# A change to a kernel

A Trainium2 kernel in raw Bass. Each change is traced through the code before it is run; then its result is given, and at the end why.

## The inputs

From the reference program:

~~~python
D_MODEL = 1024
BATCH = 1
SEQ = 1024
DEPTH = 1
MEM_LEN = 256
EPS = 1e-6
GM_GROUPS = 8
GM_GROUP_DIM = D_MODEL // GM_GROUPS
GM_WIDTH = GM_GROUPS * GM_GROUP_DIM
GM_CHUNK = 128
SSD_INNER = 2 * D_MODEL
SSD_HEAD_DIM = 64
SSD_HEADS = SSD_INNER // SSD_HEAD_DIM
SSD_GROUPS = 4
SSD_HPG = SSD_HEADS // SSD_GROUPS
SSD_STATE = 128
SSD_CONV = 4
SSD_CHUNK = 128
SSD_XBC = SSD_INNER + 2 * SSD_GROUPS * SSD_STATE
X_HEADS = 4
X_HEAD_DIM = D_MODEL // X_HEADS
FFN_DIM = 2816
FFN_CONV = 3
N_BRANCH = 2
IN_SIZES = (GM_WIDTH, GM_WIDTH, SSD_INNER, SSD_XBC, SSD_HEADS, D_MODEL, D_MODEL)
IN_COLS = sum(IN_SIZES)
kernel_name = "hybrid_gmlp_ssd_memxattn_convffn"
~~~

The reference program's inputs, by name, type and shape:

~~~text
x: float32 [1, 1024, 1024]
mem: float32 [1, 256, 1024]
norm_pre_mix: float32 [1, 1024]
norm_post_mix: float32 [1, 1024]
norm_pre_mem: float32 [1, 1024]
norm_mem_kv: float32 [1, 1024]
norm_post_mem: float32 [1, 1024]
norm_pre_ffn: float32 [1, 1024]
norm_post_ffn: float32 [1, 1024]
w_in: float32 [1, 1024, 9248]
gm_v_norm: float32 [1, 1024]
gm_w_s: float32 [1, 8, 128, 128]
gm_b_s: float32 [1, 8, 128]
ssd_conv_w: float32 [1, 4, 3072]
ssd_conv_b: float32 [1, 3072]
ssd_dt_bias: float32 [1, 32]
ssd_a_log: float32 [1, 32]
ssd_d: float32 [1, 32]
ssd_norm: float32 [1, 2048]
w_branch_a: float32 [1, 1024, 1024]
w_branch_b: float32 [1, 2048, 1024]
w_out: float32 [1, 1024, 1024]
xa_w_q: float32 [1, 1024, 1024]
xa_w_kv: float32 [1, 1024, 2048]
xa_w_o: float32 [1, 1024, 1024]
ffn_w_up: float32 [1, 1024, 5632]
ffn_conv_w: float32 [1, 3, 5632]
ffn_conv_b: float32 [1, 5632]
ffn_w_down: float32 [1, 2816, 1024]
~~~

## The kernel

This version passes the check below. Parts that the changes do not touch are left out, as marked.

~~~python
import concourse.bass as bass
from concourse import mybir
from contextlib import ExitStack
F32 = mybir.dt.float32
F32R = mybir.dt.float32r
ALU = mybir.AluOpType
ACT = mybir.ActivationFunctionType
AX = mybir.AxisListType
P = 128
SEQ = 1024
DM = 1024
KT = DM // P
NT = SEQ // P
HALF = 512
MEM = 256
# ... lines 16 to 19 left out
XG = HPG * HD // P
# ... lines 21 to 25 left out
FFN_TILES = 22
FFN_CONV = 3
FFN_STEPS = FFN_TILES // 2
XH = 4
XHD = 256
SSD_TILES = 16
# ... lines 32 to 45 stand in the diff
NORM_TILES = [8, 2, 8, 8]
NORM_T0 = [0, 8, 10, 18]
NORM_H0 = [0, 8, 9, 17]
NORM_G0 = [0, 16, 24, 40]
PRE_X, PRE_MEM_TOK, PRE_MEM, PRE_FFN = range(4)
def trunk(nc, a, out):
    ctx = ExitStack()
# ... lines 53 to 56 left out
    with ctx:
        def sb(name, shape, dt=F32, c=ctx):
            return c.enter_context(nc.sbuf_tensor(name, shape, dt))
        def sem(name):
            return ctx.enter_context(nc.semaphore(name))
        act_hi = sb("act_hi", [P, KT, SEQ], F32R)
        act_lo = sb("act_lo", [P, KT, SEQ], F32R)
        w_raw = sb("w_raw", [P, 2, 1024])
        w_hi = sb("w_hi", [P, 2, 1024], F32R)
        w_lo = sb("w_lo", [P, 2, 1024], F32R)
        ident = sb("ident", [P, P])
        tri = sb("tri", [P, P])
        after = sb("after", [P, P])
# ... lines 70 to 136 left out
        ssd.close()
        base.close()
        mixp = ExitStack()
        r2 = sb("r2", [P, NT, DM], c=mixp)
        r1 = sb("r1", [P, NT, DM], c=mixp)
        bs_bc = sb("bs_bc", [P, 8, P], c=mixp)
        junk2 = sb("junk2", [P, DM], c=mixp)
        y_in = sb("y_in", [P, 3, 4 * HALF], c=mixp)
        gate_in = sb("gate_in", [P, 3, SEQ], c=mixp)
        g_tmp = sb("g_tmp", [P, 2, HALF], c=mixp)
        mixp.close()
# ... lines 148 to 160 stand in the diff
        junk3 = sb("junk3", [P, DM], c=memp)
        bank_junk3 = sb("bank_junk3", [P, HALF], c=memp)
        memp.close()
        att = ExitStack()
        q_t = sb("q_t", [P, 2, SEQ], c=att)
        prob = sb("prob", [P, NT, MEM], c=att)
# ... lines 167 to 171 left out
        att.close()
        post2 = ExitStack()
        post_gain2 = sb("post_gain2", [P, DM], c=post2)
        junk4 = sb("junk4", [P, DM], c=post2)
# ... lines 176 to 190 left out
        bank = [ctx.enter_context(nc.psum_tensor(f"bank{i}", [P, HALF], F32)) for i in range(8)]
        w_in = [sem(f"w_in{i}") for i in range(2)]
        w_hi_done = sem("w_hi_done")
        w_split = sem("w_split")
        w_begun = sem("w_begun")
        sp_held = sem("sp_held")
        held = sem("held")
        masks = sem("masks")
        x_in = [sem(f"x_in{i}") for i in range(4)]
        rows_in, dt_cp, ws_in, dt_in = sem("rows_in"), sem("dt_cp"), sem("ws_in"), sem("dt_in")
        c_tr, c_ev = sem("c_tr"), sem("c_ev")
        n_sq, n_var, n_rt, n_xs = sem("n_sq"), sem("n_var"), sem("n_rt"), sem("n_xs")
        n_xa = sem("n_xa")
        n_tr, n_hi, n_lo = sem("n_tr"), sem("n_hi"), sem("n_lo")
        dt_w, dt_mm, dt_dve, dt_act, dt_cum, dt_exp = [sem(f"dt_{n}") for n in ("w", "mm", "dve", "act", "cum", "exp")]
        z_mm, z_ev, t_mm, t_ev, cv, sl, xt, xe = [sem(n) for n in ("z_mm", "z_ev", "t_mm", "t_ev", "cv", "sl", "xt", "xe")]
        g_mm, g_ev = sem("g_mm"), sem("g_ev")
        g_st = [sem(f"g_st{i}") for i in range(2)]
        y_st = sem("y_st")
        gc = sem("group_consts")
        xd_s, sk, rh, seg, ex, cb, sc, xdd_s = [sem(n) for n in ("xd_done", "skip_done", "rh", "seg", "ex", "cb", "sc", "xdd_done")]
        yd, yo, st, pv, yy, sq, ysv, ysr, ys, yt, ye = [sem(n) for n in ("yd", "yo", "st", "pv", "yy", "sq", "ysv", "ysr", "ys", "yt", "ye")]
        v_mm, v_ev, v_sq, v_var, v_rt, v_sc = [sem(n) for n in ("v_mm", "v_ev", "v_sq", "v_var", "v_rt", "v_sc")]
        gate_ld = [sem(f"gate_ld{i}") for i in range(3)]
        m_mm, m_ev, b_cp = [sem(n) for n in ("m_mm", "m_ev", "b_cp")]
        bs_in = sem("bs_in")
        b_mm, b_ev, b_hi, b_lo = [sem(n) for n in ("b_mm", "b_ev", "b_hi", "b_lo")]
        y_ld = [sem(f"y_ld{i}") for i in range(3)]
# ... lines 219 to 224 stand in the diff
        out_st = sem("out_st")
        o_xp = sem("o_xp")
        NORMS = (PRE_MEM, PRE_FFN)
        FIRST_ORDER = (0, 2, 1, 3)
        LEAD = 1
# ... lines 230 to 232 left out
        def yth(g, k):
            return g * NT + (k + Y_LEAD)
        LAST = GROUPS - 1
        GC = 9
        def y_half(h):
# ... lines 238 to 273 stand in the diff
                    if ready and t % 4 == 0:
# ... lines 275 to 281 stand in the diff
        SPLITS += [(p, kt, h * HALF, HALF) for p in (1, 2, 3) for h in range(2) for kt in range(KT)]
        def splits_done(p, h, kt):
            return kt + 1 if p == 0 else 8 + 16 * (p - 1) + 8 * h + kt + 1
        def split_source(k):
            p, kt, c0, n = SPLITS[k]
# ... lines 287 to 291 left out
            if p == 2:
                return r2[:, c0 // P:c0 // P + 4, kt * P:(kt + 1) * P]
# ... lines 294 to 300 left out
        def _(sp):
# ... lines 302 to 308 left out
            def load(i, slot, src, dst=None):
                if not (isinstance(i, int) and i < 2):
                    sp.wait_ge(w_split, i - 1)
                if not isinstance(i, int):
                    sp.sem_inc(sp_held, 1)
                sp.dma_start(w_raw[:, slot, :] if dst is None else dst, src).then_inc(w_in[slot], 16)
            def channel_tile(w, col):
                return w[:, bass.ds(col, P)].rearrange("(k p) c -> p k c", p=P)
            def token_tile(w, part, col):
                return w[2 * part * P:2 * (part + 1) * P, bass.ds(col, HALF)].rearrange("(k p) c -> p k c", p=P)
            def raw(slot, k):
                return w_raw[:, slot, :].rearrange("p (k c) -> p k c", k=k)
# ... lines 321 to 325 left out
            def ssd_loads(g, start=0):
                for j in range(start, SSD_TILES):
                    i = g * SSD_TILES + j
                    if j < 4:
                        load(i, j % 2, token_tile(win, j, Z_OFF + g * HALF), raw(j % 2, 2))
                    else:
                        load(i, j % 2, channel_tile(win, ssd_cols(g)[j - 4]), raw(j % 2, KT))
# ... lines 333 to 340 stand in the diff
                for j in range(8):
                    load(i0 + j, j % 2, channel_tile(w, j * P), raw(j % 2, KT))
# ... lines 343 to 353 stand in the diff
            def up_loads(i, step, pair):
                col = step * 2 * P + pair * P
                load(i, 0, channel_tile(up, col), raw(0, KT))
                load(i + 1, 1, channel_tile(up, col + FFN_TILES * P), raw(1, KT))
            def down_loads(i, step):
                rows_v = down[bass.ds(step * 2 * P, 2 * P), :].rearrange("(k p) c -> p k c", p=P)
                for n in range(2):
                    load(i + n, n, rows_v[:, :, n * HALF:(n + 1) * HALF], raw(n, 2))
# ... lines 362 to 381 left out
        def _(pool):
# ... lines 383 to 394 left out
            def split(i, slot, loads):
                pool.wait_ge(w_begun, i + LEAD)
                pool.wait_ge(w_in[slot], loads * 16)
                if not isinstance(i, int):
                    pool.sem_inc(held, 1)
                nc.gpsimd.tensor_scalar(w_hi[:, slot, :], w_raw[:, slot, :], 1.0, 1.0, ALU.mult, ALU.mult).then_inc(w_hi_done, 1)
                pool.wait_ge(w_hi_done, i + 1)
                nc.gpsimd.tensor_tensor(w_lo[:, slot, :], w_raw[:, slot, :], w_hi[:, slot, :].bitcast(F32),
                                        ALU.subtract).then_inc(w_split, 1)
# ... lines 404 to 436 left out
            for t in range(POOL_ADDS):
                pool.wait_ge(o_y, 1 + t + 1)
                nc.gpsimd.tensor_tensor(r1[:, t, :], r1[:, t, :], r2[:, t, :], ALU.add).then_inc(o_xp, 1)
        @block.tensor
        def _(pe):
            pe.sem_inc(yd, LEAD)
            pe.sem_inc(w_begun, LEAD)
# ... lines 444 to 448 left out
            def norm_transposes(u, src, free=None, halves=None):
                tiles = NORM_TILES[u]
                per = min(4, tiles)
                for h in range(tiles // per) if halves is None else halves:
                    if u < PRE_MEM:
                        pe.wait_ge(n_xs, NORM_T0[u] + per * (h + 1))
                    else:
                        pe.wait_ge(n_xs, NORM_T0[PRE_MEM] + 4 * (u - PRE_MEM) + 2 * (h + 1))
                        pe.wait_ge(n_xa, 4 * (u - PRE_MEM) + 2 * (h + 1))
                    for kt in range(KT):
                        q = h * KT + kt
                        if q >= 8 or q >= 4 and u == PRE_MEM_TOK:
                            pe.wait_ge(n_lo, NORM_G0[u] + q - 3)
                        elif free:
                            free(q)
                        for i in range(per):
                            m = nc.tensor.transpose(bank[norm_bank(u, q)][:, i * P:(i + 1) * P],
                                                    src[:, h * per + i, kt * P:(kt + 1) * P], ident[:, :])
                        m.then_inc(n_tr, 1)
            for h in range(2):
                norm_transposes(PRE_X, x_tok, lambda q: pe.wait_ge(c_ev, 4), [h])
# ... lines 470 to 512 left out
            def gate_half(g, q):
                j = 10 + q // 2
                if q % 2 == 0:
                    pe.wait_ge(w_split, g * SSD_TILES + (j + 1))
# ... lines 517 to 520 left out
                channels_half(j % 2, q % 2, q % 2, q % 2 == 0).then_inc(g_mm, 1)
            def to_tokens(g, idx):
                pe.wait_ge(sl, nth(g, 6, idx + 1))
                for h in range(2):
                    q = 2 * idx + h
                    pe.wait_ge(xe, nth(g, 10, max(0, q - 3)))
                    for i in range(4):
                        c = 4 * h + i
                        src = b_t if idx == XG else conv
                        m = nc.tensor.transpose(bank[4 + q % 4][:, i * P:(i + 1) * P], src[:, c * P:(c + 1) * P], ident[:, :])
                    m.then_inc(xt, 1)
            def ssd_group(g):
                def z_free(t):
                    pe.wait_ge(ye, yth(g, t + 1) - NT)
                for part in range(4):
                    pe.wait_ge(w_split, g * SSD_TILES + (part + 1))
                    tokens_tile(part % 2, part, z_mm, free=z_free)
                for idx in range(6):
                    pe.wait_ge(w_split, g * SSD_TILES + (4 + idx + 1))
                    for h in range(2):
# ... lines 541 to 545 left out
                        channels_half(idx % 2, h, b, h == 0).then_inc(t_mm, 1)
# ... lines 547 to 581 left out
            for n in range(2):
# ... lines 583 to 587 left out
                for part in range(4):
                    pe.wait_ge(w_split, W_V + 4 * n + part + 1)
                    tokens_tile(part % 2, part, v_mm, free=v_free)
            def mix(g):
                for h in range(2):
                    q = 2 * g + h
                    if q >= 4:
                        pe.wait_ge(m_ev, 2 * (q - 4) + 1)
# ... lines 596 to 600 left out
            def branch_tile(part, j, i):
                pe.wait_ge(w_split, W_BRANCH + i + 1)
                for h in range(2):
                    r = 16 * part + 2 * j + h
                    if r < 4:
                        pe.wait_ge(v_ev, 8 + r + 1)
                    elif r < 20:
                        pe.wait_ge(b_cp, r - 3)
                    else:
                        pe.wait_ge(b_ev, 2 * (r - 4 - 16) + 1)
                    def ready(kt, part=part, h=h):
                        if j == 0 and (part or h == 0):
                            pe.wait_ge(b_lo, splits_done(part, h, kt))
                    channels_half(i % 2, h, r % 4, h == 0, before=ready).then_inc(b_mm, 1)
                    if part == 0 and r >= 8:
                        if r == 8:
                            pe.wait_ge(v_sc, 8)
                        mix(r - 8)
# ... lines 619 to 636 stand in the diff
                    def free(t, n=n):
                        if n:
                            pe.wait_ge(o_ev, 16 * u + t + 1)
                            pe.wait_ge(o_sq, 16 * u + t + 1)
                        else:
                            free0(t)
                    def ready(kt, h, n=n):
                        if n == 0 and u == 0:
                            pe.wait_ge(b_lo, splits_done(3, h, kt))
                        elif n == 0 and h == 0:
                            pe.wait_ge(s_lo, kt + 1)
                    for part in range(4 - 2 * n):
                        pe.wait_ge(w_split, i0 + 4 * n + part + 1)
                        tokens_tile(part % 2, part, o_mm, free=free, ready=ready)
                pe.wait_ge(w_split, i0 + 7)
                for t in range(NT + OUT_LAG):
                    if t < NT:
                        m = tokens_block(0, 2, t, t, begins=t == 0)
                        if t == NT - 1:
                            m.then_inc(w_begun, 1)
                    if t == OUT_LAG:
                        pe.wait_ge(w_split, i0 + 8)
                    if t >= OUT_LAG:
                        tokens_block(1, 3, t - OUT_LAG, t - OUT_LAG).then_inc(o_mm, 1)
            def mix_banks(t):
# ... lines 662 to 691 stand in the diff
                    b = 4 + t // 2
                    if h and t % 2 == 0:
                        pe.wait_ge(p_ev, 4 * (h - 1) + t // 2 + 1)
                    for d in range(2):
                        m = nc.tensor.matmul(bank[b][:, (t % 2) * MEM:(t % 2 + 1) * MEM], q_t[:, d, t * P:(t + 1) * P],
                                             k_t[:, 2 * h + d, :], start=d == 0, stop=d == 1)
                    if t % 2:
                        m.then_inc(s_mm, 1)
                if h + 1 < XH:
                    queries(h + 1)
# ... lines 702 to 709 left out
                for q in range(4):
                    d, half = q // 2, q % 2
# ... lines 712 to 715 left out
            out_product(1, W_O, lambda t: pe.wait_ge(p_ev, 16) if t >= 4 else pe.wait_ge(q_ev, 16))
            norm_transposes(PRE_FFN, r2, banks_read(1), [0])
            def first_products():
                for half in range(2):
                    if half:
                        norm_transposes(PRE_FFN, r2, halves=[1])
                    for w in range(2):
                        pe.wait_ge(w_split, W_FFN + (w + 1))
                        def ready(kt, half=half, w=w):
                            if w == 0:
                                pe.wait_ge(n_lo, NORM_G0[PRE_FFN] + 8 * half + kt + 1)
                        channels_half(w, half, 2 * w + half, half == w, before=ready).then_inc(f_mm, 1)
            def up_products(i, u):
                for w in range(2):
                    pe.wait_ge(w_split, i + (w + 1))
                    for half in range(2):
                        b = 2 * w + half
                        if isinstance(u, int) and u == 1:
                            pe.wait_ge(f_ev, FIRST_ORDER.index(b) + 1)
                        else:
                            pe.wait_ge(f_ev, u * 4 + (b - 3))
                        channels_half(w, half, b, half == 0).then_inc(f_mm, 1)
            def down_block(step, r, n, t, f0, begins=False):
                pe.wait_ge(d_ad, step * 16 + (r + 1))
                for k in range(2):
                    fh, fl = (x[:, f0 + k, t * P:(t + 1) * P] for x in (f_hi, f_lo))
                    wh, wl = (w[:, n, k * HALF:(k + 1) * HALF] for w in (w_hi, w_lo))
                    for j, (x, w) in enumerate(((fh, wh), (fh, wl), (fl, wh))):
                        m = nc.tensor.matmul(bank[4 + r % 4][:, :], x, w, start=k == 0 and j == 0,
                                             stop=k == 1 and j == 2)
                        if begins and k == 0 and j == 0:
                            m.then_inc(w_begun, 1)
                m.then_inc(d_mm, 1)
            def down_products(i, step):
                pe.wait_ge(f_l, step * 2 + 2)
                for n in range(2):
                    pe.wait_ge(w_split, i + (n + 1))
# ... lines 753 to 766 left out
            for r, (n, t) in enumerate(LAST_ORDER):
                if t == 0:
                    pe.wait_ge(w_split, W_LAST + 7 + n)
                down_block(last, r, n, t, 2, r == 0)
        @block.scalar
        def _(act):
            A = nc.scalar.activation
# ... lines 774 to 777 left out
            def row_load(dst, src):
                act.dma_start(dst, src).then_inc(rows_in, 16)
# ... lines 780 to 787 left out
            def square(u, t, src, jk):
                if NORM_T0[u] + t:
                    act.wait_ge(n_sq, NORM_T0[u] + t)
                A(jk[:, :], src[:, t, :], ACT.Square, accum_out=stat[:, t:t + 1]).then_inc(n_sq, 1)
            def root(u, t, n=1):
                act.wait_ge(n_var, 2 * (NORM_H0[u] + t) + 2)
                A(stat_s[:, t:t + n], stat_r[:, t:t + n], ACT.Sqrt).then_inc(n_rt, 1)
            def norm_high(u, gain0, q, hi=act_hi):
                per = min(4, NORM_TILES[u]) * P
                h, kt = q // KT, q % KT
                act.wait_ge(n_tr, NORM_G0[u] + q + 1)
                A(hi[:, kt, h * per:(h + 1) * per], bank[norm_bank(u, q)][:, 0:per], ACT.Copy,
                  scale=consts[:, 3, gain0 + kt:gain0 + kt + 1]).then_inc(n_hi, 1)
# ... lines 801 to 822 left out
            def ssd_group(g):
# ... lines 824 to 831 left out
                for idx in range(6):
                    for h in range(2):
# ... lines 834 to 838 left out
                        A(xbc_raw[:, idx % 2, CONV - 1 + h * HALF:CONV - 1 + (h + 1) * HALF],
                          bank[2 * (idx % 2) + h][:, :], ACT.Copy).then_inc(t_ev, 1)
# ... lines 841 to 847 left out
                def y_square(c):
                    act.wait_ge(yy, nth(g, 32, 4 * c + 4))
                    act.wait_ge(sq, nth(g, 8, c))
                    A(sq_junk[:, :], xs[:, c, :], ACT.Square, accum_out=stat[:, c:c + 1]).then_inc(sq, 1)
                for c in range(NT):
                    for h in range(2):
                        act.wait_ge(seg, g * 16 + (2 * c + h + 1))
                        act.wait_ge(yd, nth(g, 8, c))
                        A(scores[:, h, :], bank[4 + h][:, :], ACT.Exp).then_inc(ex, 1)
# ... lines 857 to 861 left out
                A(stat_s[:, :], stat_r[:, :], ACT.Sqrt).then_inc(ysr, 1)
# ... lines 863 to 868 left out
            act.wait_ge(n_lo, NORM_G0[1])
# ... lines 870 to 875 left out
            def gate_load(k):
                if k >= 11:
                    act.wait_ge(b_ev, 4 * (k - 11) + 4)
                elif k >= 3:
                    act.wait_ge(m_ev, 4 * (k - 3) + 4)
                act.dma_start(gate_in[:, k % 3, :], gates_dram[(16, 8, 0)[k // 8] + k % 8]).then_inc(gate_ld[k % 3], 16)
            def y_load(m):
                if m >= 3:
                    act.wait_ge(b_lo, 2 * (m - 3) + 2 if m < 7 else 12)
                if m < 4:
                    src = ssd_dram[2 * m:2 * m + 2].rearrange("j p t -> p j t")
                else:
                    h, k = (m - 4) // 2, 8 + 4 * (m % 2)
                    src = ssd_dram[k:k + 4, :, h * HALF:(h + 1) * HALF].rearrange("j p t -> p j t")
                act.dma_start(y_in[:, m % 3, :].rearrange("p (j t) -> p j t", j=2 if m < 4 else 4), src).then_inc(y_ld[m % 3], 16)
            def high(k):
# ... lines 892 to 895 left out
                if p == 0:
                    act.wait_ge(w_begun, W_V + 4 + kt // 2 + 2 + LEAD)
                else:
                    act.wait_ge(b_mm, 16 * p - 1 + c0 // HALF)
                if p == 2:
                    act.wait_ge(m_ev, 32)
                if p == 3:
                    act.wait_ge(b_ev, 32 + 2 * (2 * kt + c0 // HALF) + 2)
                A(split_part(k, act_hi), split_source(k), ACT.Copy).then_inc(b_hi, 1)
# ... lines 905 to 908 left out
            def v_evac(n):
                for t in range(NT):
                    act.wait_ge(v_mm, 8 * n + t + 1)
                    A(r2[:, t, n * HALF:(n + 1) * HALF], bank[t][:, :], ACT.Gelu_apprx_tanh).then_inc(v_ev, 1)
# ... lines 913 to 920 left out
            for t in range(NT):
# ... lines 922 to 924 left out
                A(junk2[:, :], r2[:, t, :], ACT.Square, accum_out=stat[:, t:t + 1]).then_inc(v_sq, 1)
            act.wait_ge(v_var, 2)
            A(stat_s[:, :], stat_r[:, :], ACT.Sqrt).then_inc(v_rt, 1)
            y_load(5)
            y_load(6)
            def branch_evac(r):
                act.wait_ge(b_mm, r + 1)
                A(r1[:, r // 2, (r % 2) * HALF:(r % 2 + 1) * HALF], bank[r % 4][:, :], ACT.Copy).then_inc(b_cp, 1)
# ... lines 933 to 943 left out
            for k in range(10, 18):
                gate_load(k)
            for k in range(24, 32):
                high(k)
            gate_load(18)
# ... lines 949 to 955 stand in the diff
                square(PRE_MEM_TOK, t, mem_tok, junk2)
            root(PRE_MEM_TOK, 0, 2)
# ... lines 958 to 969 stand in the diff
                act.wait_ge(p_ev, 16)
                for kt in range(KT):
                    A(act_hi[:, kt, :], src[:, kt, :], ACT.Copy).then_inc(s_hi, 1)
            def bank_square(u, n, t, jk):
                act.wait_ge(o_mm, 16 * u + 8 * n + t + 1)
# ... lines 975 to 978 left out
                A(jk, bank[t][:, :], ACT.Square, accum_out=(stat_n, stat)[n][:, t:t + 1]).then_inc(o_sq, 1)
# ... lines 980 to 984 left out
            def pre_square(u, t, jk):
                act.wait_ge(o_x, 8 * u + t + 1)
                square(NORMS[u], t, r1, jk)
            def post_root(u, t):
                act.wait_ge(o_var, 17 * u + 2 * t + 3)
                A(stat_s[:, t:t + 1], stat_r[:, t:t + 1], ACT.Sqrt).then_inc(o_rt, 1)
            def pre_scale(u, t):
                act.wait_ge(n_rt, NORM_H0[NORMS[u]] + t + 1)
                A(r2[:, t, :], r1[:, t, :], ACT.Copy, scale=stat_s[:, t:t + 1]).then_inc(n_xa, 1)
            def post_norm(u, jk, bank_jk):
                for t in range(NT):
                    bank_square(u, 1, t, bank_jk)
                    if t >= 3:
                        root(NORMS[u], t - 3)
                    if t >= 2:
                        pre_square(u, t - 2, jk)
                    post_root(u, t)
                    if t >= 3 and t % 2:
                        pre_scale(u, t - 3)
            def first_highs(u, gain0, jk):
                for q in range(8):
                    if q == 0:
                        root(NORMS[u], NT - 3)
                    if q == 4:
                        pre_scale(u, NT - 2)
                    if 1 <= q < 3:
                        pre_square(u, NT - 3 + q, jk)
# ... lines 1012 to 1028 stand in the diff
            for h in range(XH):
                for t in range(NT):
                    act.wait_ge(a_mx, 5 * h + 5)
                    if h:
                        act.wait_ge(a_tr, 4 * h)
                    A(prob[:, t, :], bank[4 + t // 2][:, (t % 2) * MEM:(t % 2 + 1) * MEM], ACT.Exp,
# ... lines 1035 to 1037 left out
                for q in range(4):
                    act.wait_ge(p_mm, 4 * h + q + 1)
                    A(r2[:, 2 * h + q // 2, (q % 2) * HALF:(q % 2 + 1) * HALF], bank[4 + q][:, :], ACT.Copy).then_inc(p_ev, 1)
            split_highs(r2)
# ... lines 1042 to 1047 left out
            def raw_evac(u, b, first=False):
                if not first:
                    act.wait_ge(f_cv, u * 7 + (-4 if b < 2 else -1))
                A(up_raw[:, b // 2, FFN_CONV - 1 + (b % 2) * HALF:FFN_CONV - 1 + (b % 2 + 1) * HALF],
                  bank[b][:, :], ACT.Copy).then_inc(f_ev, 1)
            def gated(u, step, p):
                act.wait_ge(f_cv, u * 7 + 3)
                A(up_a[:, :], up_a[:, :], ACT.Gelu_apprx_tanh).then_inc(f_gl, 1)
# ... lines 1056 to 1058 left out
                A(f_hi[:, p, :], up_a[:, :], ACT.Copy).then_inc(f_h, 1)
# ... lines 1060 to 1066 left out
            act.wait_ge(n_lo, NORM_G0[PRE_FFN] + 16)
# ... lines 1068 to 1079 left out
            for t in range(NT):
                act.wait_ge(d_ad, 4 + 16 * last + LAST_ORDER.index((1, t)) + 1)
                act.wait_ge(o_sq, 32 + t)
                A(junk5[:, :], r2[:, t, :], ACT.Square, accum_out=stat[:, t:t + 1]).then_inc(o_sq, 1)
                act.wait_ge(o_var, 34 + 2 * t + 2)
                A(stat_s[:, t:t + 1], stat_r[:, t:t + 1], ACT.Sqrt).then_inc(o_rt, 1)
        @block.vector
        def _(dve):
# ... lines 1088 to 1094 left out
            def variance(u, t, n=1, between=None):
                dve.wait_ge(n_sq, NORM_T0[u] + t + n)
                s = slice(t, t + n)
                V.tensor_scalar(stat_v[:, s], stat[:, s], 1.0 / DM, EPS, ALU.mult, ALU.add).then_inc(n_var, 1)
                if between:
                    between()
                dve.wait_ge(n_var, 2 * (NORM_H0[u] + t) + 1)
                V.reciprocal(stat_r[:, s], stat_v[:, s]).then_inc(n_var, 1)
            def scale(u, t, src, dst):
                dve.wait_ge(n_rt, NORM_H0[u] + (0 if u == PRE_MEM_TOK else t) + 1)
                V.tensor_scalar(dst[:, t, :], src[:, t, :], stat_s[:, t:t + 1], None, ALU.mult).then_inc(n_xs, 1)
            def norm_low(u, gain0, q, hi=act_hi, lo=act_lo):
# ... lines 1107 to 1109 left out
                dve.wait_ge(n_hi, NORM_G0[u] + q + 1)
                V.scalar_tensor_tensor(out=lo[:, kt, s], in0=bank[norm_bank(u, q)][:, 0:per],
                                       scalar=consts[:, 3, gain0 + kt:gain0 + kt + 1], in1=hi[:, kt, s].bitcast(F32),
                                       op0=ALU.mult, op1=ALU.subtract).then_inc(n_lo, 1)
# ... lines 1114 to 1124 left out
            V.tensor_tensor(dtw_lo[:, :, :], dtw[:, :, :], dtw_hi[:, :, :].bitcast(F32), ALU.subtract).then_inc(dt_w, 1)
# ... lines 1126 to 1172 left out
            def ssd_group(g):
# ... lines 1174 to 1200 left out
                def token_evac(idx):
                    for h in range(2):
                        q = 2 * idx + h
                        dve.wait_ge(xt, g * 10 + (q + 1))
                        src = bank[4 + q % 4][:, :].rearrange("p (c d) -> p c d", d=P)
                        dst = b_tok[:, 4 * h:4 * h + 4, :] if idx == XG else xs[:, 4 * h:4 * h + 4, idx * P:(idx + 1) * P]
                        V.tensor_copy(dst, src).then_inc(xe, 1)
# ... lines 1208 to 1269 left out
            def low(k):
                dve.wait_ge(b_hi, k + 1)
                V.tensor_tensor(split_part(k, act_lo), split_source(k), split_part(k, act_hi).bitcast(F32),
                                ALU.subtract).then_inc(b_lo, 1)
# ... lines 1274 to 1276 left out
            V.tensor_scalar(stat_v[:, :], stat[:, :], 1.0 / DM, EPS, ALU.mult, ALU.add).then_inc(v_var, 1)
# ... lines 1278 to 1280 left out
            for t in range(NT):
                V.tensor_scalar(r2[:, t, :], r2[:, t, :], stat_s[:, t:t + 1], None, ALU.mult).then_inc(v_sc, 1)
            dve.wait_ge(bs_in, 16)
            def mix(g):
                for h in range(2):
# ... lines 1286 to 1288 left out
                    V.scalar_tensor_tensor(out=out_q, in0=bank[4 + q % 4][:, :].rearrange("p (c t) -> p c t", t=P),
                                           scalar=consts[:, 3, 32 + g:33 + g],
                                           in1=bs_bc[:, g, :].unsqueeze(1).to_broadcast([P, 4, P]),
                                           op0=ALU.mult, op1=ALU.add).then_inc(m_ev, 1)
                    dve.wait_ge(gate_ld[g % 3], 16 * (g // 3 + 1))
                    dve.wait_ge(m_ev, 2 * q + 1)
                    V.tensor_tensor(out_q, out_q, gate_in[:, g % 3, h * HALF:(h + 1) * HALF].rearrange("p (c t) -> p c t", t=P),
                                    ALU.mult).then_inc(m_ev, 1)
            for g in range(6):
                mix(g)
            for k in range(8, 16):
                low(k)
            mix(6)
# ... lines 1302 to 1307 stand in the diff
                s = slice(h * HALF, (h + 1) * HALF)
                gate = gate_in[:, k % 3, s]
                dve.wait_ge(b_mm, 16 + q + 1)
                dve.wait_ge(gate_ld[k % 3], 16 * (k // 3 + 1))
                if q < 16:
# ... lines 1313 to 1320 left out
                    V.tensor_tensor(r1[:, j, s], r1[:, j, s], g_tmp[:, h, :], ALU.add).then_inc(b_ev, 1)
                if q == 17:
                    variance(PRE_MEM_TOK, 0, 2)
                    for t in range(2):
                        scale(PRE_MEM_TOK, t, mem_tok, mem_tok)
# ... lines 1326 to 1331 stand in the diff
                        low(i)
            def out_evac(u, n, t, gain):
                dve.wait_ge(o_sq, 16 * u + 8 * n + t + 1)
                s = slice(n * HALF, (n + 1) * HALF)
                V.tensor_tensor(r2[:, t, s], bank[t][:, :], gain[:, s], ALU.mult).then_inc(o_ev, 1)
            def first_stats(u):
                dve.wait_ge(o_sq, 16 * u + 8)
                V.tensor_scalar(stat_w[:, :], stat_n[:, :], 1.0 / DM, EPS, ALU.mult, ALU.add).then_inc(o_var, 1)
            def post_var(u, t, between):
                dve.wait_ge(o_sq, 16 * u + 8 + t + 1)
                dve.wait_ge(o_var, 17 * u + 2 * t + 1)
                V.scalar_tensor_tensor(out=stat_v[:, t:t + 1], in0=stat[:, t:t + 1], scalar=1.0 / DM,
# ... lines 1344 to 1352 left out
            def post_norm(u, gain):
                first_stats(u)
                for t in range(NT):
                    post_var(u, t, lambda: out_evac(u, 1, t, gain))
                    if t >= 2:
                        variance(NORMS[u], t - 2, between=lambda: residual(u, t - 1))
                    elif t:
                        residual(u, t - 1)
                    if t >= 3 and t % 2 == 0:
                        scale(NORMS[u], t - 3, r1, r2)
            dve.wait_ge(gain_in, 16)
            for t in range(NT):
                out_evac(0, 0, t, post_gain)
            dve.wait_ge(xr_in, 16)
            post_norm(0, post_gain)
# ... lines 1368 to 1377 stand in the diff
            for h in range(XH):
                for b in range(4):
                    dve.wait_ge(s_mm, 4 * h + b + 1)
                    V.tensor_reduce(out=a_max[:, 2 * b:2 * b + 2], in_=bank[4 + b][:, :].rearrange("p (t m) -> p t m", m=MEM),
                                    axis=AX.X, op=ALU.max).then_inc(a_mx, 1)
# ... lines 1383 to 1392 left out
            for kt in range(KT):
                dve.wait_ge(s_hi, kt + 1)
                V.tensor_tensor(act_lo[:, kt, :], r2[:, kt, :], act_hi[:, kt, :].bitcast(F32), ALU.subtract).then_inc(s_lo, 1)
# ... lines 1396 to 1401 left out
            V.memset(r2[:, :, :], 0.0).then_inc(o_y, 1)
# ... lines 1403 to 1423 left out
            def low_pair(u, p):
                dve.wait_ge(f_h, u + 1)
                V.tensor_tensor(f_lo[:, p, :], up_a[:, :], f_hi[:, p, :].bitcast(F32), ALU.subtract).then_inc(f_l, 1)
# ... lines 1427 to 1458 left out
            def last_norm(t):
# ... lines 1460 to 1462 left out
                if t >= POOL_ADDS:
                    dve.wait_ge(o_y, 1 + t + 1)
                    V.tensor_tensor(r1[:, t, :], r1[:, t, :], r2[:, t, :], ALU.add).then_inc(o_x, 1)
            def last_var(t):
                dve.wait_ge(o_sq, 32 + t + 1)
                V.tensor_scalar(stat_v[:, t:t + 1], stat[:, t:t + 1], 1.0 / DM, EPS, ALU.mult, ALU.add).then_inc(o_var, 1)
# ... lines 1469 to 1503 left out
~~~

## The check

Each version is built for the chip and then run in the instruction-level simulator with its race detector on. The run must end, and the outputs must be finite and agree with the reference within bounds. A version can fail by a data race, a semaphore race, a deadlock, NaN or inf, wrong values, a read of memory that it has not written, or a refusal by the build. The simulator fills memory that was never written with NaN and refuses most reads of bytes that still belong to an earlier tile. The race detector takes semaphore waits and drains, with what follows from them, as order. Queue order serves between TensorE's matmuls and transposes, except in the row-tile case below; on another engine it does not order a compute instruction's write after an earlier compute instruction's read, whatever the distance. It also counts as data races, when nothing orders them, two engines on one PSUM bank and 32-partition quadrant, reads included; two matmuls from different row tiles of one tiling mode into one bank and quadrant; and two Pool instructions in which different Q7 cores both read or both write the same 16 partitions, the cores being counted from each operand's start partition. A wait on an engine's compute instruction covers its earlier compute instructions. Most reads of SBUF or PSUM bytes last written under another tensor's name are refused, padding included.

## Change 1, to the kernel above

~~~diff
--- before.py
+++ after.py
@@ -32,14 +32,14 @@
 W_SSD = 0
 W_V = W_SSD + GROUPS * SSD_TILES
 W_BRANCH = W_V + 8
-W_OUT = W_BRANCH + 32
+W_OUT = W_BRANCH + 24
 W_VM = W_OUT + 8
-W_Q = W_VM + 8
+W_Q = W_VM + 4
 W_O = W_Q + 8
 W_FFN = W_O + 8
 FFN_W = 6
-BRANCH_A = ["a0", "a1", "a2", "k0", "k1", "a3", "k2", "k3", "a4", "k4", "a5", "k5", "a6", "k6", "k7", "a7"]
-BRANCH_A = [(name[0] == "k", int(name[1])) for name in BRANCH_A]
+KV_TILES = 12
+KV_AFTER = {2: range(0, 3), 3: range(3, 6), 4: range(6, 8), 5: range(8, 10), 6: range(10, 12)}
 W_LAST = W_FFN - 2 + (FFN_STEPS - 1) * FFN_W
 LAST_ORDER = [(n, t - 3 * n) for t in range(NT + 3) for n in range(2) if 0 <= t - 3 * n < NT]
 POOL_ADDS = 6
@@ -148,13 +148,18 @@
         keep.close()
         later = ExitStack()
         pad = sb("ws_t_place", [P, 8, P], c=later)
+        kvw = ExitStack()
+        mem_tok = sb("mem_tok", [P, 2, DM], c=kvw)
+        kv_raw = sb("kv_raw", [P, 2, 1024], c=kvw)
+        kv_hi = sb("kv_hi", [P, 2, 1024], F32R, kvw)
+        kv_lo = sb("kv_lo", [P, 2, 1024], F32R, kvw)
+        kvw.close()
         r2_ = sb("r2_place", [P, NT, DM], c=later)
         r1_ = sb("r1_place", [P, NT, DM], c=later)
         kv = ExitStack()
         v_tok = sb("v_tok", [P, 2, DM], c=kv)
         k_t = sb("k_t", [P, 8, MEM], c=kv)
         memp = ExitStack()
-        mem_tok = r2_[:, 0:2, :]
         mem_hi = sb("mem_hi", [P, KT, MEM], F32R, memp)
         mem_lo = sb("mem_lo", [P, KT, MEM], F32R, memp)
         post_gain = sb("post_gain", [P, DM], c=memp)
@@ -219,6 +224,8 @@
         s_hi, s_lo = sem("s_hi"), sem("s_lo")
         o_mm, o_ev, o_sq, o_var, o_rt, o_y, o_x = [sem(n) for n in ("o_mm", "o_ev", "o_sq", "o_var", "o_rt", "o_y", "o_x")]
         gain_in, xr_in, mem_in = sem("gain_in"), sem("xr_in"), sem("mem_in")
+        kv_in = [sem(f"kv_in{i}") for i in range(2)]
+        kv_begun, kv_h, kv_l = sem("kv_begun"), sem("kv_h"), sem("kv_l")
         k_mm, k_ev = sem("k_mm"), sem("k_ev")
         q_mm, q_ev, s_mm, a_mx, a_ex, a_pn, a_tr, a_te, p_mm, p_ev = [sem(n) for n in ("q_mm", "q_ev", "s_mm", "a_mx", "a_ex", "a_pn", "a_tr", "a_te", "p_mm", "p_ev")]
         f_mm, f_ev, f_cv, f_gl, f_h, f_l, d_mm, d_ad = [sem(n) for n in ("f_mm", "f_ev", "f_cv", "f_gl", "f_h", "f_l", "d_mm", "d_ad")]
@@ -238,36 +245,36 @@
             return zs[:, 4 * h:4 * h + 4, :].rearrange("p a b -> p (a b)").rearrange("p (j c t) -> p j c t", j=XG, c=4)
         def bc(ap, shape):
             return ap.unsqueeze(2).to_broadcast(shape)
-        def wcols(slot, k):
-            return w_hi[:, slot, k * P:(k + 1) * P], w_lo[:, slot, k * P:(k + 1) * P]
+        RING = (w_hi, w_lo, w_begun)
+        KV_RING = (kv_hi, kv_lo, kv_begun)
         def norm_bank(u, q):
             if u != PRE_MEM_TOK and q < 8:
                 return q
             return 4 + q % 4
-        def channels_half(slot, half, bk, first_inc, hi=act_hi, lo=act_lo, n=HALF, before=None):
+        def channels_half(slot, half, bk, first_inc, hi=act_hi, lo=act_lo, n=HALF, before=None, ring=RING):
             for kt in range(KT):
                 if before:
                     before(kt)
-                wh, wl = wcols(slot, kt)
+                wh, wl = (w[:, slot, kt * P:(kt + 1) * P] for w in ring[:2])
                 ah, al = (t[:, kt, half * n:(half + 1) * n] for t in (hi, lo))
                 for i, (w, x) in enumerate(((wh, ah), (wh, al), (wl, ah))):
                     m = nc.tensor.matmul(bank[bk][:, 0:n], w, x, start=kt == 0 and i == 0,
                                          stop=kt == KT - 1 and i == 2)
                     if first_inc and kt == 0 and i == 0:
-                        m.then_inc(w_begun, 1)
+                        m.then_inc(ring[2], 1)
             return m
-        def tokens_block(slot, part, t, bk, hi=act_hi, lo=act_lo, begins=False, kk_only=None):
+        def tokens_block(slot, part, t, bk, hi=act_hi, lo=act_lo, begins=False, kk_only=None, ring=RING):
             for kk in range(2) if kk_only is None else [kk_only]:
                 kt = 2 * part + kk
-                wh, wl = (w[:, slot, kk * HALF:(kk + 1) * HALF] for w in (w_hi, w_lo))
+                wh, wl = (w[:, slot, kk * HALF:(kk + 1) * HALF] for w in ring[:2])
                 ah, al = (x[:, kt, t * P:(t + 1) * P] for x in (hi, lo))
                 for i, (x, w) in enumerate(((ah, wh), (ah, wl), (al, wh))):
                     m = nc.tensor.matmul(bank[bk][:, :], x, w, start=kt == 0 and i == 0,
                                          stop=kt == KT - 1 and i == 2)
                     if begins and kk == 0 and i == 0:
-                        m.then_inc(w_begun, 1)
+                        m.then_inc(ring[2], 1)
             return m
-        def tokens_tile(slot, part, done, tiles=NT, hi=act_hi, lo=act_lo, free=None, bk0=0, ready=None):
+        def tokens_tile(slot, part, done, tiles=NT, hi=act_hi, lo=act_lo, free=None, bk0=0, ready=None, ring=RING):
             for kk in range(2):
                 kt = 2 * part + kk
                 for t in range(tiles):
@@ -275,7 +282,7 @@
                         ready(kt, t // 4)
                     if kt == 0 and free:
                         free(t)
-                    m = tokens_block(slot, part, t, bk0 + t, hi, lo, begins=t == 0, kk_only=kk)
+                    m = tokens_block(slot, part, t, bk0 + t, hi, lo, begins=t == 0, kk_only=kk, ring=ring)
                     if kt == KT - 1:
                         m.then_inc(done, 1)
         SPLITS = [(0, kt, 0, SEQ) for kt in range(KT)]
@@ -333,8 +340,8 @@
             ssd_loads(0)
             with sp.Fori(1, GROUPS) as g:
                 ssd_loads(g)
-            def token_loads(i0, w, col0=0):
-                for n in range(2):
+            def token_loads(i0, w, col0=0, halves=2):
+                for n in range(halves):
                     for part in range(4):
                         load(i0 + 4 * n + part, part % 2, token_tile(w, part, col0 + n * HALF), raw(part % 2, 2))
             def channel_loads(i0, w):
@@ -343,11 +350,9 @@
             token_loads(W_V, win, V_OFF)
             channel_loads(W_BRANCH, a["w_branch_b"][0, 0:DM, :])
             channel_loads(W_BRANCH + 8, a["w_branch_b"][0, DM:2 * DM, :])
-            for i, (key, j) in enumerate(BRANCH_A):
-                w = a["xa_w_kv"][0, :, 0:DM] if key else a["w_branch_a"][0]
-                load(W_BRANCH + 16 + i, i % 2, channel_tile(w, j * P), raw(i % 2, KT))
+            channel_loads(W_BRANCH + 16, a["w_branch_a"][0])
             token_loads(W_OUT, a["w_out"][0])
-            token_loads(W_VM, a["xa_w_kv"][0], DM)
+            token_loads(W_VM, a["xa_w_kv"][0], DM + HALF, 1)
             channel_loads(W_Q, a["xa_w_q"][0])
             token_loads(W_O, a["xa_w_o"][0])
             up, down = a["ffn_w_up"][0], a["ffn_w_down"][0]
@@ -619,18 +624,23 @@
             for part in range(2):
                 for j in range(8):
                     branch_tile(part, j, 8 * part + j)
-            for i, (key, j) in enumerate(BRANCH_A):
-                if key:
-                    pe.wait_ge(w_split, W_BRANCH + 16 + i + 1)
-                    if j < 4:
-                        pe.wait_ge(n_lo, NORM_G0[PRE_MEM])
-                    else:
-                        pe.wait_ge(k_ev, j - 3)
-                    channels_half(i % 2, 0, 4 + j % 4, True, mem_hi, mem_lo, MEM).then_inc(k_mm, 1)
+            def kv_product(m):
+                pe.wait_ge(kv_l, m + 1)
+                if m < 4:
+                    pe.wait_ge(n_lo, NORM_G0[PRE_MEM])
+                elif m <= 8:
+                    pe.wait_ge(k_ev, m - 3)
+                if m < 8:
+                    channels_half(m % 2, 0, 4 + m % 4, True, mem_hi, mem_lo, MEM, ring=KV_RING).then_inc(k_mm, 1)
                 else:
-                    branch_tile(2, j, 16 + i)
-                    if j == 1:
-                        norm_transposes(PRE_MEM_TOK, mem_tok, lambda q: pe.wait_ge(m_ev, 32))
+                    tokens_tile(m % 2, m - 8, k_mm, 2, mem_hi, mem_lo, bk0=4, ring=KV_RING,
+                                free=lambda t: pe.wait_ge(k_ev, 4 + t + 1))
+            for j in range(8):
+                branch_tile(2, j, 16 + j)
+                if j == 1:
+                    norm_transposes(PRE_MEM_TOK, mem_tok, lambda q: pe.wait_ge(m_ev, 32))
+                for m in KV_AFTER.get(j, ()):
+                    kv_product(m)
             OUT_LAG = 3
             def out_product(u, i0, free0):
                 for n in range(2):
@@ -662,30 +672,42 @@
                 if t < 4:
                     pe.wait_ge(b_ev, 32 + 2 * (12 + t) + 1)
                 else:
-                    pe.wait_ge(k_ev, t + 1)
+                    pe.wait_ge(k_ev, 10)
             out_product(0, W_OUT, mix_banks)
             def banks_read(u):
                 def free(q):
                     pe.wait_ge(o_ev, 16 * u + 8 + q + 1)
                     pe.wait_ge(o_sq, 16 * u + 8 + q + 1)
                 return free
-            for n in range(2):
-                norm_transposes(PRE_MEM, r2, banks_read(0), [n])
-                for part in range(4):
-                    pe.wait_ge(w_split, W_VM + 4 * n + part + 1)
-                    tokens_tile(part % 2, part, k_mm, 2, mem_hi, mem_lo,
-                                free=lambda t, n=n: pe.wait_ge(n_lo, NORM_G0[PRE_MEM] + 2 * n + t + 1), bk0=2 * n)
+            for part in range(4):
+                pe.wait_ge(w_split, W_VM + part + 1)
+                tokens_tile(part % 2, part, k_mm, 2, mem_hi, mem_lo, free=banks_read(0))
+            def values_read(q):
+                if q < 2:
+                    pe.wait_ge(k_ev, 10 + q + 1)
+                else:
+                    banks_read(0)(q)
+            norm_transposes(PRE_MEM, r2, values_read, [0])
+            def first_queries():
+                for half in range(2):
+                    if half:
+                        norm_transposes(PRE_MEM, r2, halves=[1])
+                    for d in range(2):
+                        pe.wait_ge(w_split, W_Q + d + 1)
+                        def ready(kt, half=half, d=d):
+                            if d == 0:
+                                pe.wait_ge(n_lo, NORM_G0[PRE_MEM] + 8 * half + kt + 1)
+                        channels_half(d, half, 2 * d + half, half == d, before=ready).then_inc(q_mm, 1)
             def queries(h):
                 for d in range(2):
                     pe.wait_ge(w_split, W_Q + 2 * h + d + 1)
                     for half in range(2):
-                        r = 4 * h + 2 * d + half
-                        if h:
-                            pe.wait_ge(q_ev, r - 3)
-                        channels_half(d, half, 2 * d + half, half == 0).then_inc(q_mm, 1)
+                        b = 2 * d + half
+                        pe.wait_ge(q_ev, FIRST_ORDER.index(b) + 1 if h == 1 else 4 * h + b - 3)
+                        channels_half(d, half, b, half == 0).then_inc(q_mm, 1)
+            first_queries()
             pe.wait_ge(n_lo, NORM_G0[PRE_FFN])
             pe.wait_ge(k_ev, 12)
-            queries(0)
             for h in range(XH):
                 pe.wait_ge(q_ev, 4 * h + 4)
                 for t in range(NT):
@@ -949,7 +971,7 @@
             for k in range(32, 40):
                 high(k)
             act.wait_ge(b_lo, 40)
-            act.dma_start(mem_tok, a["mem"][0].rearrange("(t p) d -> p t d", p=P)).then_inc(mem_in, 16)
+            act.dma_start(mem_tok[:, :, :], a["mem"][0].rearrange("(t p) d -> p t d", p=P)).then_inc(mem_in, 16)
             gate_load(19)
             act.wait_ge(mem_in, 16)
             for t in range(2):
@@ -958,12 +980,39 @@
             gate_load(20)
             for q in range(8):
                 norm_high(PRE_MEM_TOK, 24, q, mem_hi)
-            for key, j in BRANCH_A:
-                if key:
-                    act.wait_ge(k_mm, j + 1)
-                    A(k_t[:, j, :], bank[4 + j % 4][:, 0:MEM], ACT.Copy).then_inc(k_ev, 1)
-                elif 2 <= j <= 4:
+            def kv_load(m):
+                if m >= 2:
+                    act.wait_ge(kv_l, m - 1)
+                w = a["xa_w_kv"][0]
+                if m < 8:
+                    src = w[:, m * P:(m + 1) * P]
+                else:
+                    src = w[2 * (m - 8) * P:2 * (m - 7) * P, DM:DM + HALF]
+                act.dma_start(kv_raw[:, m % 2, :].rearrange("p (k c) -> p k c", k=KT if m < 8 else 2),
+                              src.rearrange("(k p) c -> p k c", p=P)).then_inc(kv_in[m % 2], 16)
+            def kv_high(m):
+                act.wait_ge(kv_in[m % 2], 16 * (m // 2 + 1))
+                if m >= 2:
+                    act.wait_ge(kv_begun, m)
+                A(kv_hi[:, m % 2, :], kv_raw[:, m % 2, :], ACT.Copy).then_inc(kv_h, 1)
+                if m + 2 < KV_TILES:
+                    kv_load(m + 2)
+            kv_load(0)
+            kv_load(1)
+            kv_high(0)
+            kv_high(1)
+            for j in range(2, 7):
+                if j <= 4:
                     gate_load(19 + j)
+                for m in KV_AFTER[j]:
+                    if 2 <= m + 1 < KV_TILES:
+                        kv_high(m + 1)
+                    if m < 8:
+                        act.wait_ge(k_mm, m + 1)
+                        A(k_t[:, m, :], bank[4 + m % 4][:, 0:MEM], ACT.Copy).then_inc(k_ev, 1)
+            for t in range(2):
+                act.wait_ge(k_mm, 8 + t + 1)
+                A(v_tok[:, t, 0:HALF], bank[4 + t][:, :], ACT.Copy).then_inc(k_ev, 1)
             for k in range(40, 56):
                 high(k)
             def split_highs(src):
@@ -1012,17 +1061,22 @@
                         root(NORMS[u], NT - 3 + q)
                     norm_high(NORMS[u], gain0, q)
             post_norm(0, junk3, bank_junk3[:, :])
-            first_highs(0, 8, junk3)
-            for n in range(2):
-                if n:
-                    for q in range(8, 16):
-                        norm_high(PRE_MEM, 8, q)
-                for t in range(2):
-                    act.wait_ge(k_mm, 8 + 2 * n + t + 1)
-                    A(v_tok[:, t, n * HALF:(n + 1) * HALF], bank[2 * n + t][:, :], ACT.Copy).then_inc(k_ev, 1)
+            def last_scales(u, jk):
+                root(NORMS[u], NT - 3)
+                for t in (NT - 2, NT - 1):
+                    pre_square(u, t, jk)
+                    root(NORMS[u], t)
+                pre_scale(u, NT - 2)
+            last_scales(0, junk3)
+            for t in range(2):
+                act.wait_ge(k_mm, 10 + t + 1)
+                A(v_tok[:, t, HALF:DM], bank[t][:, :], ACT.Copy).then_inc(k_ev, 1)
+            for q in range(16):
+                norm_high(PRE_MEM, 8, q)
             def query_evac(h):
-                for r in range(4):
-                    act.wait_ge(q_mm, 4 * h + r + 1)
+                for i in range(4):
+                    r = FIRST_ORDER[i] if h == 0 else i
+                    act.wait_ge(q_mm, 4 * h + i + 1)
                     A(q_t[:, r // 2, (r % 2) * HALF:(r % 2 + 1) * HALF], bank[r][:, :], ACT.Copy).then_inc(q_ev, 1)
             act.wait_ge(n_lo, NORM_G0[PRE_FFN])
             query_evac(0)
@@ -1302,6 +1356,10 @@
             for k in range(16, 24):
                 low(k)
             mix(7)
+            def kv_low(m):
+                dve.wait_ge(kv_h, m + 1)
+                V.tensor_tensor(kv_lo[:, m % 2, :], kv_raw[:, m % 2, :], kv_hi[:, m % 2, :].bitcast(F32),
+                                ALU.subtract).then_inc(kv_l, 1)
             for q in range(32):
                 j, h = q // 2 % 8, q % 2
                 k = 8 + q // 2
@@ -1326,6 +1384,12 @@
                 if q == 19:
                     for k in range(8):
                         norm_low(PRE_MEM_TOK, 24, k, mem_hi, mem_lo)
+                    kv_low(0)
+                    kv_low(1)
+                if q % 2 and (q - 16) // 2 in KV_AFTER:
+                    for m in KV_AFTER[(q - 16) // 2]:
+                        if 2 <= m + 1 < KV_TILES:
+                            kv_low(m + 1)
                 if q in (14, 15, 30, 31):
                     first = 24 + 16 * (q // 16) + 8 * h
                     for i in range(first, first + 8):
@@ -1368,10 +1432,13 @@
             def norm_lows(u, gain0):
                 residual(u, NT - 1)
                 scale(NORMS[u], NT - 3, r1, r2)
+                if u == 0:
+                    for t in (NT - 2, NT - 1):
+                        variance(NORMS[u], t)
                 for q in range(16):
                     if q == 4:
                         scale(NORMS[u], NT - 1, r1, r2)
-                    if q < 2:
+                    if u and q < 2:
                         variance(NORMS[u], NT - 2 + q)
                     norm_low(NORMS[u], gain0, q)
             norm_lows(0, 8)
~~~

### Trace

1. Hunks in order.
- Constants: `W_OUT` = W_BRANCH+24, `W_Q` = W_VM+4; `KV_TILES`, `KV_AFTER` replace `BRANCH_A`.
- SBUF: `mem_tok`, `kv_raw`, `kv_hi`, `kv_lo` in stack `kvw`, closed before `r2_`.
- Semaphores: `kv_in[2]`, `kv_begun`, `kv_h`, `kv_l`.
- Product helpers: parameter `ring` selects weights and begun semaphore.
- sync: `branch_a` loads contiguous; `W_VM` loads only the second value half.
- tensor: `kv_product` (banks 4-7), values (banks 0,1) before the PRE_MEM transposes, `first_queries`.
- scalar: `kv_load`, `kv_high`, early `v_tok` half, `last_scales`, query evacuation order.
- vector: `kv_low`, and variances of tiles 6, 7 moved ahead for u = 0.

2. Space. Each of the four `kvw` tensors is 2·1024·4 = 8192 B, 32768 B in all, exactly `r2_place` (8·1024·4). The peak does not grow. The ring lies on r2's placeholder: raw on tiles 2-3, hi on 4-5, lo on 6-7. Five more semaphores on roughly 120 stay below the 256 on the core, of which some are reserved.

3. Do the ring's first writes meet old readers of r2? r2 is the source of splits 24..39. ACT does `act.wait_ge(b_lo, 40)` before the `mem_tok` load, and every kv load and `kv_high` follows it on that queue. `b_lo` 40 covers the DVE reads, and through `b_hi` the ACT reads. PE's mix reads lie behind `act.wait_ge(m_ev, 32)` in `high`. `kv_low(0)` waits `kv_h` 1, so it inherits that order.

4. Do r2's next writes meet ring readers? `out_evac(0, 0, t)` waits `o_sq`, which follows `o_mm`, issued by PE after `kv_product(11)`. That product waited `kv_l` 12, hence `kv_h` 12. Raw, hi and lo are all finished, and r2 is rewritten under its own name before it is read.

5. Ring by hand.
- Trip 0: `kv_load(0)`, `kv_load(1)`; `kv_high(0)` waits `kv_in[0]` 16; then `kv_load(2)` waits `kv_l` 1. DVE runs `kv_low(0)` at q = 19, so raw slot 0 is free of both readers. `kv_high(1)` likewise issues load 3 after `kv_l` 2.
- Middle, m = 2: `kv_high(2)` waits `kv_in[0]` 32 and `kv_begun` 2. Product 1 has begun, so product 0, the last user of hi/lo slot 0, is complete: the Trainium skill states that matmuls complete in program order. `kv_low(2)` waits `kv_h` 3 and inherits this.
- Last: `kv_high(11)` waits `kv_begun` 11, i.e. product 10 begun and product 9 (slot 1) done. Loads stop at 11 by `m + 2 < KV_TILES`.
Each slot has one DMA in flight, as `kv_load(m + 2)` follows the wait for load m.

6. Does the count of `kv_begun` hold? `channels_half(..., True, ...)` gives one per tile for m < 8. `tokens_tile` passes `begins=t == 0`, and `tokens_block` increments only at `kk == 0 and i == 0`: one per part. Total 12.

7. Deadlock between the three schedules? DVE's lows: q = 21 gives 2, 3; q = 23 gives 4, 5, 6; q = 25 gives 7, 8; q = 27 gives 9, 10; q = 29 gives 11. ACT's highs use the same m+1 sets.
At j = 2, ACT's `gate_load(21)` waits `b_ev` 44, two per q, met when q = 21's arithmetic ends, before DVE blocks on `kv_low(2)`. PE has finished branch tile 2 by then and starts products 0, 1 on `kv_l` 1, 2. `kv_high(2)` gets `kv_begun` 2, `kv_low(2)` follows, product 2 starts, `kv_high(3)` gets 3. `kv_load(5)` waits `kv_l` 4, produced at the same q.
At j = 3 product 3 has `kv_l` 4 already, and the same ladder gives 4, 5, 6. q = 24 needs gate 20, loaded long before. At j = 6, m = 10 gives high and low 11, and product 11 ends it. No cycle.

8. PSUM. Products 0-3 wait `n_lo` 24, so the memory transposes have left banks 4-7. Product 4 waits `k_ev` 1, and so on to 7. Values: banks 4, 5 wait `k_ev` 5 and 6 through `free` at kt = 0. Their group stays open over branch tile 6, which uses banks `r % 4`, 0-3, so its `first_mm` cannot clear it. `k_mm` reaches 9 and 10 at part 3, kk 1, and ACT brings `k_ev` to 10. `out_product(0)` asks `k_ev` 10 for t >= 4: banks 4-7 all read.

9. `v_tok` is now half-written early. Over which bytes? It follows `r1_`, most likely where `bs_bc` and `junk2` stood (the stack lines between are left out). `bs_bc` is read by DVE's mix, finished by `m_ev` 32. `junk2` was last written by ACT's own squares. Is ACT's later write ordered? `n_sq` goes to `variance`, then `n_var`, which ACT's `root(PRE_MEM_TOK, 0, 2)` waits. Yes.

10. Second value half: tiles W_VM..+3, slots part % 2, W_VM = 104, W_Q = 108, W_FFN = 124, all even. Banks 0, 1 wait `o_ev` and `o_sq` through `banks_read(0)`. The transposes then wait `k_ev` 11, 12 for q < 2 and `banks_read` for the rest. `k_ev` 11 comes from ACT after `last_scales`.
Can that block? `root(5)` uses `n_var` from DVE's t = 7 trip; `pre_square(6)` needs `o_x` 7; DVE's `residual(7)` gives 8; `scale(5)` waits `root(5)`; `variance(6)` and `variance(7)` now precede `norm_low(0)`. Had they stayed at q = 1, a stall would follow; the `if u == 0` lines remove it. `pre_scale(6)` brings `n_xa` to 4, and `scale(7)` at q = 4 brings `n_xs` to 14, as half 1 asks.

11. `first_queries`. Order of banks: half 0 gives 0, 2; half 1 gives 1, 3, equal to `FIRST_ORDER`. Bank 0 starts after `n_lo` 25, bank 2 after `n_lo` 32. Half-1 transposes use banks 4-7 and wait `n_lo` 29 upward. `w_begun` for tile 1 comes at half 1, d = 1, when tile 0 is fully used, so Pool cannot overwrite slot 0 early; split W_Q+1 needs only tile 0 begun, hence no stall. norm_high's half-1 writes of `act_hi` are disjoint from the half-0 reads.
`query_evac(0)` takes bank `FIRST_ORDER[i]` at `q_mm` i+1. `queries(1)` waits index+1, later ones 4h+b-3: h = 2, b = 0 gives 5, the right evacuation. Scores on banks 4-7 wait `n_lo` 40 and `k_ev` 12.

12. Operands: `kv_raw` F32 by HWDGE without cast; ACT writes F32R hi, DVE F32R lo with an F32 bitcast input, starting at partition 0. Shapes: m >= 8 loads 256 rows × 512 columns as k = 2, matching `kk * HALF`. The columns DM..DM+HALF and DM+HALF.. cover both halves of `v_tok`.

13. Weighing. Nothing printed fails. Pool's split ranges and some SP loads are left out. The riskiest new access is the kv ring lying over r2; `act.wait_ge(b_lo, 40)` closes its start and `pe.wait_ge(kv_l, m + 1)` with `o_mm` its end. The forecast is a pass.

Verdict before the run: it passes the check (chance of passing: 85 in 100).

### Result

The version passed the check.

## Why change 1 passed

A near version deadlocked:

~~~text
DeadlockException: Deadlock detected!
simulate(): machine quiescent with 45 timeline(s) still parked — deadlock:
  core 0 I-343: parked on SemWait { wait: SyncWait { sync_type: semaphore, id: 103, ant_name: Some("w_split"), wait_mode: sem_ge_imm, wait_value: Some(110), wait_reg: None }, receive_overhead_ns: 0 }
  core 0 I-4795: parked on SemWait { wait: SyncWait { sync_type: semaphore, id: 203, ant_name: Some("k_ev"), wait_mode: sem_ge_imm, wait_value: Some(11), wait_reg: None }, receive_overhead_ns: 29 }
[cut]
~~~

From that version to this one:

~~~diff
--- before.py
+++ after.py
@@ -1433,8 +1433,11 @@
                 residual(u, NT - 1)
                 scale(NORMS[u], NT - 3, r1, r2)
+                if u == 0:
+                    for t in (NT - 2, NT - 1):
+                        variance(NORMS[u], t)
                 for q in range(16):
                     if q == 4:
                         scale(NORMS[u], NT - 1, r1, r2)
-                    if q < 2:
+                    if u and q < 2:
                         variance(NORMS[u], NT - 2 + q)
                     norm_low(NORMS[u], gain0, q)
~~~

The weak point is the handover between ACT and DVE before the PRE_MEM norm. `last_scales(0, junk3)` on ACT now runs `root(NORMS[u], t)` for tiles 6 and 7 before the second value half is copied and before any PRE_MEM `norm_high`. For tile 7 it waits `n_var` 2·(9+7)+2 = 34, which only `variance(NORMS[u], 7)` on DVE supplies.

The lines under `if u == 0:` put both variances ahead of the loop. DVE can then reach `norm_low` q = 0, which waits `n_hi` 25, with ACT free to give it.

In the near version `if q < 2:` placed tile 7's variance after `norm_low` q = 0. DVE waits for ACT's first `norm_high`; ACT, earlier in its own queue, waits for that variance. ACT and DVE each take their instructions in order, so crossed waits never end.

The message shows likely downstream waiters. `k_ev` 11 fits `values_read(0)` on PE, since the copy giving 11 follows `last_scales`. `w_split` 110 fits the load of tile 111: tile 109's split needs tile 108 begun, and `first_queries` begins it. The ACT and DVE waits themselves are not in the printed part.

On a chip. No chip run of this version is shown, and a pass in the simulator leaves that open.

The trace in hindsight. Step 10 decided it: it named the `if u == 0` lines and the stall they remove, and the near run bears that out. One phrase there is false: "Had they stayed at `q = 1`". Under `if q < 2`, tile 6's variance was at q = 0, already ahead of `norm_low` q = 0; only tile 7's was at q = 1, and it alone closed the cycle. Step 9's "most likely where `bs_bc` and `junk2` stood" rested on left-out stack lines. The pass settles, for the simulator, its overlap doubt, step 2's space and step 7's schedule. Step 13 called the ring over r2 the riskiest access; the near run points to the variance order instead.

To carry over. When one engine's statistics steps move ahead of its norm writes, check that the other engine issues every value those steps wait for before its own first wait on those writes.
